# A change to a kernel

A Trainium2 kernel in Tile. Each change is traced through the code before it is run; then its result is given, and at the end why.

## The inputs

From the reference program:

~~~python
D_MODEL = 1024
BATCH = 1
SEQ = 2048
DEPTH = 2
GRID_W = 64
CTX_LEN = 256
EPS = 1e-6
ROPE_THETA = 10000.0
Q_BLOCK = 128
A_HEADS = 8
A_NOPE = 64
A_ROPE = 32
A_V = 64
A_QK = A_NOPE + A_ROPE
KV_LORA = 256
Q_LORA = 768
A_WIDTH = A_HEADS * A_V
B_HEADS = 4
B_DK = 64
B_DV = 128
B_KW = B_HEADS * B_DK
B_WIDTH = B_HEADS * B_DV
GATE_RANK = 16
GATE_TAU = 16.0
CHUNK = 64
C_HEADS = 16
C_HD = 64
C_WIDTH = C_HEADS * C_HD
WIN_ROWS = 8
WIN_COLS = 16
EVEN_SPLITS = (Q_LORA, KV_LORA, A_ROPE, A_WIDTH, B_KW, B_KW, B_WIDTH, 2 * GATE_RANK, B_WIDTH)
EVEN_IN = sum(EVEN_SPLITS)
ODD_IN = 4 * C_WIDTH
N_EVEN = (DEPTH + 1) // 2
N_ODD = DEPTH // 2
kernel_name = "hybrid_mla_gla_natten_prefix_dit"
_drawn_inputs = setup_inputs
def setup_inputs(seed: int = 0) -> dict:
    key = jax.random.key(seed)
    ks = jax.random.split(key, 23)
    D = D_MODEL
    def normal(i, shape, s=1.0):
        return s * jax.random.normal(ks[i], shape, jnp.float32)
    def gain(i, shape):
        return 1.0 + normal(i, shape, 0.05)
    return {
        "x": normal(0, (BATCH, SEQ, D)),
        "c": normal(1, (BATCH, D)),
        "ctx": normal(2, (BATCH, CTX_LEN, D)),
        "c_ctx": normal(3, (D,)),
        "norm_g": gain(4, (DEPTH, D)),
        "ada_w": normal(5, (DEPTH, D, 3 * D), 0.5 * D ** -0.5),
        "ada_b": normal(6, (DEPTH, 3 * D), 0.02),
        "ev_w_in": normal(7, (N_EVEN, D, EVEN_IN), D ** -0.5),
        "ev_q_norm": gain(8, (N_EVEN, Q_LORA)),
        "ev_w_uq": normal(9, (N_EVEN, Q_LORA, A_HEADS * A_QK), Q_LORA ** -0.5),
        "ev_kv_norm": gain(10, (N_EVEN, KV_LORA)),
        "ev_w_ukv": normal(11, (N_EVEN, KV_LORA, A_HEADS * (A_NOPE + A_V)), KV_LORA ** -0.5),
        "ev_q_gain": gain(12, (N_EVEN, A_QK)),
        "ev_k_gain": gain(13, (N_EVEN, A_QK)),
        "ev_gate_w": normal(14, (N_EVEN, 2, GATE_RANK, B_KW), GATE_RANK ** -0.5),
        "ev_gate_b": normal(15, (N_EVEN, 2, B_KW), 0.1),
        "ev_gla_norm": gain(16, (N_EVEN, B_WIDTH)),
        "ev_w_out": normal(17, (N_EVEN, A_WIDTH + B_WIDTH, D), (A_WIDTH + B_WIDTH) ** -0.5),
        "od_w_in": normal(18, (N_ODD, D, ODD_IN), D ** -0.5),
        "od_q_gain": gain(19, (N_ODD, C_HD)),
        "od_k_gain": gain(20, (N_ODD, C_HD)),
        "od_rpb": normal(21, (N_ODD, C_HEADS, 2 * WIN_ROWS - 1, 2 * WIN_COLS - 1), 0.1),
        "od_w_out": normal(22, (N_ODD, C_WIDTH, D), C_WIDTH ** -0.5),
    }
def setup_inputs(seed=0):
    import zlib
    import numpy as np
    out = dict(_drawn_inputs(seed))
    spreads = {}
    factors = {'ctx': 3.381,
     'norm_g': 4.144,
     'ada_b': 3.806,
     'ev_q_norm': 8.0,
     'ev_w_uq': 6.519,
     'ev_kv_norm': 8.0,
     'ev_q_gain': 8.0,
     'ev_k_gain': 8.0,
     'ev_gate_b': 8.0,
     'ev_gla_norm': 7.983,
     'od_q_gain': 8.0,
     'od_k_gain': 8.0,
     'od_rpb': 8.0}
    for name, (base, spread) in spreads.items():
        noise = np.random.default_rng([zlib.crc32(name.encode()), seed]).standard_normal(out[name].shape)
        drawn = base * np.exp(spread * noise) if base else spread * noise
        out[name] = jnp.asarray(drawn.astype(out[name].dtype))
    for name, factor in factors.items():
        out[name] = (out[name] * factor).astype(out[name].dtype)
    return out
~~~

## The kernel

This version passes the check below. Parts that the changes do not touch are left out, as marked.

~~~python
import numpy as np
from contextlib import ExitStack
import concourse.bacc as _bacc
import concourse.bass as bass
import concourse.tile as tile
from concourse import mybir
from concourse.bass_utils import run_bass_kernel_spmd
from concourse.masks import make_identity
F32 = mybir.dt.float32
F32R = mybir.dt.float32r
AF = mybir.ActivationFunctionType
ALU = mybir.AluOpType
AX = mybir.AxisListType
PSUM = bass.MemoryType.PSUM
P = 128
D = 1024
KD = D // P
SEQ = 2048
CTX = 256
T = SEQ + CTX
NT = T // P
NCT = CTX // P
EPS = 1e-6
A_HEADS, A_NOPE, A_ROPE, A_V = 8, 64, 32, 64
A_QK = A_NOPE + A_ROPE
# ... lines 26 to 28 left out
A_SCALE = A_QK ** -0.5
AXES = ((32, 8, 8), (64, 16, 16))
# ... lines 31 to 36 left out
def win_start(ax, q):
    n, w, _ = AXES[ax]
# ... lines 39 to 55 left out
def pieces(kind, ax, g, a, n):
    blocks, u = BLOCKS[kind][ax], AXES[ax][2]
    out = []
    for p in range(n):
# ... lines 60 to 62 left out
        else:
            out.append([p, i, 1])
    return out
class Kern:
    def __init__(self, tc, nc, ins, scr):
        self.tc, self.nc, self.i, self.scr = tc, nc, ins, scr
        self.n = 0
        self.ahead, self.calls, self.chain, self.marks = [], 0, None, {}
    def pool(self, es, name, bufs=1, space=None, **kw):
        if space is None:
            return es.enter_context(self.tc.tile_pool(name=name, bufs=bufs, **kw))
        return es.enter_context(self.tc.tile_pool(name=name, bufs=bufs, space=space, **kw))
    def tl(self, pool, shape, tag, dt=F32, bufs=None):
        self.n += 1
        kw = {} if bufs is None else {"bufs": bufs}
        return pool.tile(shape, dt, tag=tag, name=f"{tag}_{self.n}", **kw)
    def act(self, out, in_, func=AF.Copy, **kw):
        return self.nc.scalar.activation(out, in_, func, **kw)
    def load(self, out, in_):
        with self.tc.issue_after(self.chain.ins) if self.chain else ExitStack():
            self.chain = self.nc.sync.dma_start(out, in_)
        return self.chain
    def mm3(self, out, lhs, rhs, ks, start=True, stop=True):
        lh, ll = lhs
        rh, rl = rhs
        n = len(ks)
        for j, k in enumerate(ks):
            self.nc.tensor.matmul(out, lh(k), rh(k), start=start and j == 0, stop=False)
            self.nc.tensor.matmul(out, lh(k), rl(k), start=False, stop=False)
            self.nc.tensor.matmul(out, ll(k), rh(k), start=False, stop=stop and j == n - 1)
    def mm3_steps(self, out, lhs, rhs, ks):
        lh, ll = lhs
        rh, rl = rhs
        n = len(ks)
        for j, k in enumerate(ks):
            self.nc.tensor.matmul(out, lh(k), rh(k), start=j == 0, stop=False)
            self.nc.tensor.matmul(out, lh(k), rl(k), start=False, stop=False)
            yield self.nc.tensor.matmul(out, ll(k), rh(k), start=False, stop=j == n - 1)
    def weave(self, main, side, ratio, lag, head=0):
        due, done, over = -float(head * ratio), [], 0.0
        while True:
            with ExitStack() as es:
                n = len(done) - lag - 1 + int(over)
                if n >= 0:
                    es.enter_context(self.tc.issue_after(done[min(n, len(done) - 1)].ins))
                if next(main, self) is self:
                    break
            self.pump()
            due += ratio
            while due >= 1:
                due -= 1
                r = next(side, None)
                if r is None:
                    over += 1
                else:
                    done.append(r)
        for _ in side:
            pass
    def pump(self):
        self.calls += 1
        while self.ahead and self.calls % 4 == 0:
            with ExitStack() as es:
                for x in self.marks.values():
                    es.enter_context(self.tc.issue_after(x.ins))
                r = next(self.ahead[0], self)
            if r is not self:
                break
            self.ahead.pop(0)
    def drain(self):
        while self.ahead:
            for _ in self.ahead.pop(0):
                pass
    @staticmethod
    def cells(tiles, js, keep=lambda t, j: True, edge=2):
        n = len(tiles)
        groups = [tiles[:edge]] + [[t] for t in tiles[edge : n - edge]] + [tiles[n - edge :]]
        return [(t, j) for g in groups for j in js for t in g if keep(t, j)]
    def pair_steps(self, ps, blk, w):
        hi, lo = self.ring
        wh, wl = w
        for n in range(2):
            c = slice((blk + n) * P, (blk + n) * P + P)
            o = ps[:, n * 256 : n * 256 + 256].rearrange("p (a t) -> p a t", a=2)
            for j, k in enumerate(range(KD)):
                self.nc.tensor.matmul(o, wh(k)[:, c], hi[:, :, k, :], start=j == 0, stop=False)
                self.nc.tensor.matmul(o, wh(k)[:, c], lo[:, :, k, :], start=False, stop=False)
                mm = self.nc.tensor.matmul(o, wl(k)[:, c], hi[:, :, k, :], start=False, stop=j == KD - 1)
                if j % 2:
                    yield mm
    def stream(self, cells, hT, cell, prep, done=None):
        last, of = {}, lambda t: t if isinstance(t, tuple) else (t,)
        for n, (t, j) in enumerate(cells):
            last["j", j] = n
            for x in of(t):
                last["t", x] = n
        tiles = list(dict.fromkeys(x for t, _ in cells for x in of(t)))
        for t in tiles[: self.hbufs]:
            if t not in hT:
                hT[t] = prep(t)
        for n, (t, j) in enumerate(cells):
            yield from cell(t, j)
            if last["j", j] == n and done:
                done(j)
            for x in of(t):
                i = tiles.index(x) + self.hbufs
                if last["t", x] == n and i < len(tiles):
                    del hT[x]
                    hT[tiles[i]] = prep(tiles[i])
    def rpow(self, out, in_, mul, add):
        g = self.nc.gpsimd
        g.tensor_scalar(out=out, in0=in_, scalar1=mul, scalar2=add, op0=ALU.mult, op1=ALU.add)
        shp = list(out.shape)
        self.power = g.tensor_tensor(out=out, in0=out, in1=self.mhalf[:, : shp[1]], op=ALU.pow)
    def consts(self, es):
        nc = self.nc
        self.cp = self.pool(es, "const")
        cp = self.cp
        self.ident = self.tl(cp, [P, P], "ident")
        make_identity(nc, self.ident[:])
        self.mtwos = self.tl(cp, [P, 64], "mtwos")
        nc.gpsimd.memset(self.mtwos[:], -2.0)
        self.mhalf = self.tl(cp, [P, 8], "mhalf")
        nc.gpsimd.memset(self.mhalf[:], -0.5)
        self.ng = self.tl(cp, [P, 2, KD], "ng")
        nc.sync.dma_start(self.ng[:], self.i["norm_g"])
        self.modA = [self.tl(cp, [P, KD, 2], f"modA{l}") for l in range(2)]
        self.modB = [self.tl(cp, [P, KD, 2], f"modB{l}") for l in range(2)]
        self.condT = self.tl(cp, [P, KD, 2], "condT")
        cond = self.tl(cp, [P, KD, 2], "cond")
        nc.sync.dma_start(cond[:], self.i["cond"])
        th = self.tl(cp, [P, KD, 2], "condth")
        self.act(th[:], cond[:], AF.Tanh, scale=0.5)
        nc.vector.scalar_tensor_tensor(out=th[:], in0=th[:], scalar=1.0, in1=cond[:], op0=ALU.add, op1=ALU.mult)
        nc.vector.tensor_scalar(out=self.condT[:], in0=th[:], scalar1=0.5, scalar2=None, op0=ALU.mult)
        self.pick = self.tl(cp, [P, 2, 2], "pick")
        nc.gpsimd.memset(self.pick[:], 0.0)
        for c in range(2):
            nc.gpsimd.memset(self.pick[:, c, c : c + 1], 1.0)
        self.gates = self.scr("gates", (2, 2, D), F32)
        self.H = self.scr("H", (2, NT, P, D), F32)
    def ada_first(self, sp, pp, tags):
        nc = self.nc
        bias = self.tl(sp, [P, 2, KD], "adabc", bufs=1)
        nc.sync.dma_start(bias[:], self.i["ada_bc"])
        wide = self.tl(sp, [P, KD, 64], "cond64", bufs=1)
        nc.gpsimd.memset(wide[:], 0.0)
        nc.vector.tensor_copy(wide[:, :, :2], self.condT[:])
        sel = self.tl(sp, [P, 2], "adasel", bufs=1)
        nc.vector.tensor_tensor(out=sel[:], in0=self.ident[:, :2], in1=self.ident[:, 64:66], op=ALU.add)
        for n, b in enumerate((0, 2, 1, 3)):
            ps = self.tl(pp, [P, 512], tags[0], bufs=2)
            for hf in range(2):
                w = self.tl(sp, [P, 4, 512], "adaw", bufs=8)
                nc.sync.dma_start(w[:], self.i["ada_w"][0, :, b, hf * 4 : hf * 4 + 4, :])
                for k in range(4):
                    r = slice((k % 2) * 64, (k % 2) * 64 + 64)
                    nc.tensor.matmul(ps[r, :], wide[:, hf * 4 + k, :], w[:, k, :], start=hf == 0 and k < 2, stop=hf == 1 and k > 1)
            row = self.tl(sp, [P, 512], "adarow", bufs=2)
            self.act(row[:], ps[:])
            pt = self.tl(pp, [P, 512], tags[1], bufs=2)
            p3 = pt[:, :8].rearrange("p (j c) -> p j c", j=4)
            for j in range(4):
                nc.tensor.matmul(p3[:, j, :], row[:, j * P : j * P + P], sel[:], start=True, stop=True)
            s = slice((b % 2) * 4, (b % 2) * 4 + 4)
            col = lambda v: v.unsqueeze(2).to_broadcast([P, 4, 2])
# ... lines 228 to 279 left out
    def prep(self, l, t, src, pp, tag):
        return self.modulate(l, t, *self.transposed(t, src, pp, tag))
    def transposed(self, t, src, pp, tag, xp=None):
# ... lines 283 to 290 left out
        ps = [self.tl(pp, [P, 4, P], tag[0], bufs=tag[1]) for _ in range(2)]
# ... lines 292 to 307 left out
    def reload(self, l, t):
        nc, sp = self.nc, self.prp
        x = self.tl(sp, [P, D], "x", bufs=1)
        nc.sync.dma_start(x[:], self.H[l, t])
        h = x[:].rearrange("p (k t) -> p k t", k=KD)
        hi, lo = self.slots(t)
        self.act(hi, h)
        nc.vector.tensor_tensor(out=lo, in0=h, in1=hi, op=ALU.subtract)
        return hi, lo
    def split_w(self, *a, **kw):
        d = {}
        for _ in self.split_steps(d, 0, *a, **kw):
            pass
        return d[0]
    def split_steps(self, dst, key, wp, src, K, cols, tag, step, rows=None, stage=None, place=None):
        nc = self.nc
        sp, bufs, width = stage or (self.prp, self.wbufs, cols)
        if place is None:
            place = [self.tl(wp, [P, K, cols], tag + z, F32R, bufs=1) for z in "hl"]
        hi, lo = dst[key] = place
        for k0 in range(0, K, step):
            s = slice(k0, min(k0 + step, K))
            for c0 in range(0, cols, width):
                c = slice(c0, c0 + width)
                w = self.tl(sp, [P, s.stop - k0, width], "wraw", bufs=bufs)
                self.wload = nc.sync.dma_start(w[:], src[:, s, c])
# ... lines 334 to 343 left out
    def even_latent(self, ws, wrest, kept):
        nc, tc = self.nc, self.tc
        self.QT = self.scr("QT", (A_HEADS, 2, A_QK + 1, T), F32)
        self.KT = self.scr("KT", (A_HEADS, 2, A_QK + 1, T), F32)
        self.Vn = self.scr("Vn", (P, NT, 512), F32)
        self.Un = self.scr("Un", (NT, P, 1568), F32)
        with ExitStack() as es:
            pp = self.pool(es, "epA", bufs=2, space=PSUM, reuse_waits="tile")
            px = ("px", 2)
            hT, lat, nat, win = {}, {}, {}, {}
            with ExitStack() as es2:
# ... lines 355 to 357 left out
                hT[0] = self.modulate(0, 0, *rows)
                hi, lo = win[0] = [self.tl(ws, [P, KD, LAT_CHUNK], "W0" + z, F32R, bufs=1) for z in "hl"]
# ... lines 360 to 366 left out
            wp = self.pool(es, "ewA", side="left", reuse_waits="tile")
            sp = self.pool(es, "esA", bufs=2, side="left", reuse_waits="tile")
            hT[1] = self.prep(0, 1, self.i["xin"], pp, px)
            for j in (1, 2):
                win[j] = self.split_w(ws, self.i["w_lat"][:, j], KD, LAT_CHUNK, f"W{j}", 2)
            behind = self.wload
            vec = self.tl(wp, [P, 8], "lnorm")
            nc.sync.dma_start(vec[:], self.i["lat_norm"])
            qkg = self.tl(wp, [P, 4], "qkg")
            nc.sync.dma_start(qkg[:], self.i["qk_gain_col"])
            gr = self.tl(wp, [P, 2, 32], "grow")
            nc.sync.dma_start(gr[:], self.i["qk_gain_row"].partition_broadcast(P))
            wuq = self.split_w(ws, self.i["w_uq"], 6, 768, "WU", 1, rows=vec[:, 0:6])
            wkv = self.split_w(wp, self.i["w_ukv"], 2, 1024, "wkv", 1, rows=vec[:, 6:8])
            ct = self.tl(wp, [P, 16, 32], "cosT")
            sn = self.tl(wp, [P, 16, 32], "sinT")
# ... lines 383 to 386 left out
            for o in range(0, T, Q_LORA):
                nc.sync.dma_start(self.KT[:, 0, A_QK, o : o + Q_LORA], one[:8])
            def gemm(*ts):
                us = {}
                for j in range(3):
                    for t in ts:
                        hi, lo = hT[t]
                        ps = self.tl(pp, [P, LAT_CHUNK], "gm", bufs=2)
                        wh, wl = win[j]
# ... lines 396 to 400 left out
                for t in ts:
                    parts = hT.pop(t)
# ... lines 403 to 432 left out
            def up(t):
# ... lines 434 to 445 left out
                qn = self.tl(sp, [P, A_HEADS, A_QK], "qn")
                kn = self.tl(sp, [P, A_HEADS, A_QK], "kn")
                vn = self.tl(sp, [P, 8, 64], "vn", bufs=1)
                sk = self.tl(sp, [P, 2, 8], "sqk")
                for h2 in range(2):
                    ps = self.tl(pp, [P, 4, A_QK], "up")
# ... lines 452 to 469 left out
                sq3 = sq[:].rearrange("p (h d) -> p h d", h=8)
                self.act(sq3, qn[:], AF.Square)
                nc.vector.tensor_reduce(out=sk[:, 0, :], in_=sq3, axis=AX.X, op=ALU.add)
                self.rpow(sk[:, 0, :], sk[:, 0, :], 1.0 / A_QK, EPS)
                nc.vector.tensor_tensor(out=qn[:], in0=qn[:], in1=sk[:, 0, :].unsqueeze(2).to_broadcast([P, 8, A_QK]), op=ALU.mult)
                sq = self.tl(sp, [P, Q_LORA], "sql", bufs=1)
                sq3 = sq[:, :512].rearrange("p (h d) -> p h d", h=8)
                self.act(sq3, kn[:, :, :64], AF.Square)
                nc.vector.tensor_reduce(out=sk[:, 1, :], in_=sq3, axis=AX.X, op=ALU.add)
                nc.vector.tensor_scalar(out=sk[:, 1, :], in0=sk[:, 1, :], scalar1=ss[:, 2:3], scalar2=None, op0=ALU.add)
                self.rpow(sk[:, 1, :], sk[:, 1, :], 1.0 / A_QK, EPS)
                rk = sk[:, 1, :].unsqueeze(2)
                nc.vector.tensor_tensor(out=kn[:, :, :64], in0=kn[:, :, :64], in1=rk.to_broadcast([P, 8, 64]), op=ALU.mult)
                nc.gpsimd.tensor_tensor(out=kn[:, :, 64:], in0=kr.unsqueeze(1).to_broadcast([P, 8, 32]), in1=rk.to_broadcast([P, 8, 32]), op=ALU.mult)
                if t >= NCT:
                    rope(qn[:, :, 64:], qn[:, :, 64:], 0, t, A_HEADS)
                nat[t] = (qn, kn)
            def fin(t):
                qn, kn = nat.pop(t)
                both = [(0, qn, self.QT), (1, kn, self.KT)]
                for z, src, dst in both[::-1] if t == NT - 1 else both:
                    col = 2 * z + (0 if t < NCT else 1)
                    for h2 in range(2):
                        ps = self.tl(pp, [P, 4, P], "px" if z and t == NT - 1 else "tp")
                        for j in range(4):
                            nc.tensor.transpose(ps[:A_QK, j, :], src[:, h2 * 4 + j, :], self.ident[:])
                        if z and t == NT - 1:
                            hl = self.tl(sp, [P, 8, P], ("lth", "ltl")[h2], F32R, bufs=1)[:].rearrange("p (j s) t -> p j s t", s=2)
                        else:
                            hl = self.tl(sp, [P, 4, 2, P], "qkhl", F32R, bufs=2)
                        hi, lo = hl[:A_QK, :, 0, :], hl[:A_QK, :, 1, :]
                        self.act(hi, ps[:A_QK], AF.Copy, scale=qkg[:A_QK, col : col + 1])
                        nc.vector.scalar_tensor_tensor(out=lo, in0=ps[:A_QK], scalar=qkg[:A_QK, col : col + 1],
                                                       in1=hi, op0=ALU.mult, op1=ALU.subtract)
                        nc.sync.dma_start(
                            dst[h2 * 4 : h2 * 4 + 4, :, :A_QK, t * P : t * P + P].rearrange("h s d t -> d (h s) t"),
                            hl[:A_QK].rearrange("d h s t -> d (h s) t").bitcast(F32))
            ada = self.ada_steps([(0, 4), (0, 5)] + [(1, b) for b in range(6)], sp, pp, "tp")
            spare = []
            def first(t, j):
                if not spare:
                    x = self.tl(sp, [P, LAT_COLS], "u", bufs=2)
                    spare.extend(x[:, n * LAT_CHUNK : (n + 1) * LAT_CHUNK] for n in range(3))
                (hi, lo), (wh, wl) = kept[t], wrest[j]
                ps = self.tl(pp, [P, LAT_CHUNK], "gm", bufs=2)
                self.mm3(ps[:], (lambda k: hi[:, k, :], lambda k: lo[:, k, :]),
                         (lambda k: wh[:, k, :], lambda k: wl[:, k, :]), range(KD))
                u = spare.pop(0)
                self.act(u, ps[:])
                nc.scalar.dma_start(self.Un[t, :, (j - 2) * LAT_CHUNK : (j - 1) * LAT_CHUNK], u)
            ahead = (_ for j in (2, 3, 4) for _ in self.rest_steps(wrest, j, ws, f"W{j - 2}"))
            for s in range(NT + 2):
                if 0 < s < NT - 1:
                    with tc.issue_after(behind.ins) if s == 1 else ExitStack():
                        hT[s + 1] = self.prep(0, s + 1, self.i["xin"], pp, px)
                if s == 0:
                    gemm(0, 1)
                elif 1 < s < NT:
                    gemm(s)
                for _ in range((s > 1) + (s in (6, 10))):
                    with tc.issue_after(self.xload.ins):
                        next(ada, None)
                for f, d in ((up, 1), (fin, 2)):
                    if s >= NT - 1:
                        for _ in zip(range(3), ahead):
                            pass
# ... lines 536 to 541 stand in the diff
    def rest_steps(self, dst, j, wp, tag):
        o, w = sum(self.REST[:j]), self.REST[j]
        src = self.i["w_rest"][:, KD * o : KD * (o + w)].rearrange("p (k c) -> p k c", k=KD)
        return self.split_steps(dst, j, wp, src, KD, w, tag, 2)
    def even_rest(self, ws, win, hT):
        nc = self.nc
        self.zaT = self.scr("zaT", (4, P, T), F32)
        with ExitStack() as es:
            wp = self.pool(es, "ewB", side="left", reuse_waits="tile")
            sp = self.pool(es, "esB", bufs=2, side="left", reuse_waits="tile")
            pp = self.pool(es, "epB", bufs=2, space=PSUM, reuse_waits="tile")
            self.ahead += [self.rest_steps(win, 0, ws, "WU"), self.rest_steps(win, 1, wp, "wr1")]
            def gated(t, j):
                wh, wl = win[j]
                for b in (0, 2):
                    ps = self.tl(pp, [P, 512], "gm")
                    yield from self.pair_steps(ps, b, (lambda k: wh[:, k, :], lambda k: wl[:, k, :]))
                    u = self.tl(sp, [P, 512], "u", bufs=4)
                    gate(u, ps)
                    nc.gpsimd.dma_start(self.zaT[b : b + 2, :, t[0] * P : t[0] * P + 256].rearrange("j p t -> p j t"),
                                        u[:].rearrange("p (j t) -> p j t", j=2))
            def gate(u, ps):
                self.last_tanh = self.act(u[:], ps[:], AF.Tanh, scale=0.5)
                nc.vector.scalar_tensor_tensor(out=u[:], in0=u[:], scalar=1.0, in1=ps[:], op0=ALU.add, op1=ALU.mult)
            def cell(t, j):
                if j == 0:
                    yield from gated(t, j)
                    return
                hi, lo = hT[t]
                wh, wl = win[j]
                w = self.REST[j]
                ps = self.tl(pp, [P, 512], "gm")
                yield from self.mm3_steps(ps[:, :w], (lambda k: hi[:, k, :], lambda k: lo[:, k, :]),
                                          (lambda k: wh[:, k, :], lambda k: wl[:, k, :]), range(KD))
                u = self.tl(sp, [P, 512], "u", bufs=4)
                if j == 1:
                    gate(u, ps)
                    nc.gpsimd.dma_start(self.Un[t, :, 1056:], u[:])
                else:
                    self.act(u[:, :w], ps[:, :w])
                    nc.gpsimd.dma_start(self.Un[t, :, (j - 2) * 352 : (j - 1) * 352], u[:, :352])
            cells = []
# ... lines 584 to 590 stand in the diff
                    cells += [(t + 1, j) for j in (2, 3, 4, 1)] + [(both, 0)] + [(t, j) for j in (2, 3, 4, 1)]
# ... lines 592 to 606 stand in the diff
                            ps = self.tl(pp, [P, 512], "mx", bufs=6)
                            mm = nc.tensor.matmul(ps[:, :w], q[:A_QK, (t % 6) * P : (t % 6) * P + P], k[:A_QK, k0 : k0 + w], start=True, stop=True)
                            nc.vector.tensor_reduce(out=m[:, t, n : n + 1], in_=ps[:, :w], axis=AX.X, op=ALU.max)
                            yield mm
                        if t == 3 and post:
                            yield post()
                    mc = self.tl(sp, [P, NT], "mc", bufs=1)
                    nc.vector.tensor_reduce(out=mc[:], in_=m[:], axis=AX.X, op=ALU.max)
                    def post(h=h, mc=mc):
                        ps = self.tl(pp, [P, 512], "mx", bufs=6)
                        mm = nc.tensor.transpose(ps[:NT, :P], mc[:], self.ident[:])
                        r = self.tl(sp, [P, P], "mr", F32R, bufs=1)
                        self.act(r[:NT], ps[:NT, :P], AF.Copy, scale=-1.0)
                        nc.gpsimd.dma_start(self.QT[h, 0, A_QK].rearrange("(t p) -> t p", p=P), r[:NT].bitcast(F32))
                        return mm
                yield post()
            self.weave(gemms, maxes(), 1.06, 30, 32)
    @staticmethod
    def back_order():
        return list(range(NCT - 1, -1, -1)) + list(range(NT - 1, NCT - 1, -1))
    def gla(self, gp, gs, g1, gd, pp, tag):
        nc = self.nc
        g = nc.gpsimd
        H = 4
        self.gQ = self.scr("gQ", (NT, P, 512), F32)
        self.gO = self.scr("gO", (NT, P, 512), F32)
        self.gE = self.scr("gE", (NT, 2, 3, 512), F32)
        raw = self.tl(gs, [P, 512], "ge")
        nc.sync.dma_start(raw[:97], self.i["gate_w"])
        gw = self.tl(g1, [98, 512], "gw", F32R, bufs=1)
        self.act(gw[:97], raw[:97])
        nc.sync.dma_start(gw[97:98].bitcast(F32), gw[96:97].bitcast(F32))
        nc.vector.tensor_tensor(out=gw[64:97], in0=raw[64:97], in1=gw[64:97], op=ALU.subtract)
        tri = self.tl(g1, [P, 4, P], "tri", bufs=1)
        nc.sync.dma_start(tri[:], self.i["tri"])
        trr = self.tl(gp, [P, 2, P], "trr", F32R, bufs=1)
        self.act(trr[:], tri[:, :2, :])
        gn = self.tl(gp, [P, 4], "gn")
        nc.sync.dma_start(gn[:], self.i["gla_norm"])
        g.tensor_scalar(out=gn[:], in0=gn[:], scalar1=0.5, scalar2=None, op0=ALU.mult)
        rT = [self.tl(gp, [98, P], f"rT{j}", F32R) for j in range(2)]
        for r in rT:
            g.memset(r[96:98, :].bitcast(F32), 1.0)
        Dl = [self.tl(gd, [P, H, P], f"D{c}") for c in range(NT)]
        fac = [self.tl(gp, [P, 4, H], f"fac{c}") for c in range(NT)]
        bank = lambda: self.tl(pp, [P, 512], tag, bufs=2)
        z4 = lambda a: a.rearrange("p (h z d) -> p h z d", z=2, h=H)
        def front(c):
            ps = bank()
            u3 = self.tl(gs, [P, 3, 32], "gu3")
            nc.sync.dma_start(u3[:], self.Un[c, :, 1024:1056].unsqueeze(1).to_broadcast([P, 3, 32]))
            nc.tensor.transpose(ps[:96, :P], u3[:].rearrange("p n d -> p (n d)"), self.ident[:])
            r = rT[c % 2]
            self.act(r[:96, :], ps[:96, :P])
            nc.vector.tensor_tensor(out=r[32:64, :], in0=ps[32:64, :P], in1=r[32:64, :], op=ALU.subtract)
            yield
            lg = bank()
            nc.tensor.matmul(lg[:], r[:], gw[:], start=True, stop=True)
            e = self.tl(gs, [P, 512], "ge")
            self.act(e[:], lg[:], AF.Abs)
            self.act(e[:], e[:], AF.Exp, scale=-1.0)
            self.act(e[:], e[:], AF.Ln, bias=1.0)
            nc.vector.scalar_tensor_tensor(out=e[:], in0=lg[:], scalar=0.0, in1=e[:], op0=ALU.min, op1=ALU.subtract)
            nc.sync.dma_start(self.gE[c, :, 2], e[0::127])
            G = self.tl(g1, [P, 512], "gG", F32R, bufs=1)
# ... lines 672 to 687 left out
            tiles[c] = qt, kt
            yield
        def back(c):
            qt, kt = tiles.pop(c)
# ... lines 692 to 716 left out
            for h in range(H):
                for z in (1, 0):
                    with self.tc.issue_after(mm.ins) if mm else ExitStack():
# ... lines 720 to 741 left out
        tiles, inputs = {}, {}
# ... lines 743 to 765 left out
        scan(list(range(NT)), slice(0, 64), nc.gpsimd, "gsf")
# ... lines 767 to 825 left out
    def even_attention(self, ap, pp, hook):
        nc = self.nc
        blocks = [(0, CTX, [0, 1])] + [(CTX + 512 * b, 512, list(range(NT))) for b in range(4)]
        TT = NT // 3
        W = TT * P
        ring = [self.tl(ap, [P, 2, W], f"akh{n}", F32R, bufs=1) for n in range(4)]
        self.att_free = ring[0]
        for kh in ring:
            nc.gpsimd.memset(kh[A_QK : A_QK + 1].bitcast(F32), 1.0)
# ... lines 835 to 837 left out
        def keys(j, p):
            K[j, p] = kh = ring[(3 * j + p) % 4]
            for a, b in parts(j, p):
                nc.sync.dma_start(kh[:A_QK, :, a:b].bitcast(F32),
                                  self.KT[2 * j : 2 * j + 2, 0, :A_QK, p * W + a : p * W + b].rearrange("h p t -> p h t"))
                yield
        def low(j, p):
            L[j, p] = kl = self.tl(ap, [P, 2, W], "akl", F32R, bufs=3)
            for a, b in parts(j, p):
                nc.sync.dma_start(kl[:A_QK, :, a:b].bitcast(F32),
                                  self.KT[2 * j : 2 * j + 2, 1, :A_QK, p * W + a : p * W + b].rearrange("h p t -> p h t"))
# ... lines 849 to 854 left out
        def load(*gens):
            for g in gens:
                for _ in g:
                    pass
        def queries(j, q0, w):
            q = self.tl(ap, [P, 4, w], "aq" if w == 512 else "aqc", F32R, bufs=2 if w == 512 else 1)
            nc.sync.dma_start(q[:A_QK, :, :].bitcast(F32), self.QT[2 * j : 2 * j + 2, :, :A_QK, q0 : q0 + w].rearrange("h z p t -> p (h z) t"))
            self.qload = nc.sync.dma_start(q[A_QK : A_QK + 1, 0::2, :].bitcast(F32),
                                           self.QT[2 * j : 2 * j + 2, 0, A_QK : A_QK + 1, q0 : q0 + w].rearrange("h p t -> p h t"))
            return q, self.qload
        pend, late, O = [], [], {}
        def tail(j, nb, n, kt, pts):
# ... lines 867 to 872 left out
            if n == len(kts) - 1:
                late.append([1, j, nb])
        def end(j, nb):
            q0, w, _ = blocks[nb]
# ... lines 877 to 885 left out
        early, sums, first = {}, {}, {}
        for j in range(4):
            if j == 0:
                early[0], _ = queries(0, 0, CTX)
# ... lines 890 to 892 left out
                early[1], _ = queries(0, CTX, 512)
# ... lines 894 to 899 left out
            for nb, (q0, w, kts) in enumerate(blocks):
# ... lines 901 to 904 left out
                if j < 3 and nb in (2, 3):
                    with self.tc.issue_after(last.ins):
# ... lines 907 to 909 left out
                def add(n, pts):
                    for i in range(2):
                        if n == 0:
                            first[i] = pts[i]
                        else:
                            a = first[i] if n == 1 else acc[i]
                            self.add = nc.vector.tensor_tensor(out=acc[i][:, :w], in0=a[:, :w], in1=pts[i][:, :w], op=ALU.add)
                for n, kt in enumerate(kts):
# ... lines 918 to 920 left out
                    for i in range(2):
                        qh, ql = Q[:, 2 * i, :], Q[:, 2 * i + 1, :]
                        ps = self.tl(pp, [P, 512], "st", bufs=3)
                        nc.tensor.matmul(ps[:, :w], kh[: A_QK + 1, i, kq], qh[: A_QK + 1, :w], start=True, stop=False)
                        nc.tensor.matmul(ps[:, :w], kh[:A_QK, i, kq], ql[:A_QK, :w], start=False, stop=False)
                        mm = nc.tensor.matmul(ps[:, :w], kl[:A_QK, i, kq], qh[:A_QK, :w], start=False, stop=True)
                        pt = self.tl(ap, [P, 512], "apt", bufs=14)
                        ex = self.act(pt[:, :w], ps[:, :w], AF.Exp, scale=A_SCALE)
                        pts.append(pt)
# ... lines 930 to 932 left out
                    pend.append((j, nb, n, kt, pts))
                    with self.tc.issue_after(mm.ins):
                        if len(pend) == 6:
                            step_late()
                            for _ in range(4):
# ... lines 938 to 946 left out
    def ln_exp(self, after, es):
        with self.tc.issue_after(after.ins):
            r = self.nc.scalar.preload_act_table_set("natural_log_exp_and_others")
        es.enter_context(self.tc.issue_after(r.ins))
    def even_mix(self, e1, win, hT):
# ... lines 952 to 954 left out
        with ExitStack() as es:
            with ExitStack() as esa:
# ... lines 957 to 965 left out
                def hook(mm, ex):
                    count[0] += 1
                    if count[0] >= 174 and count[0] % 4 == 2:
                        with self.tc.issue_after(mm.ins), self.tc.issue_after(ex.ins), self.tc.issue_after(self.add.ins):
# ... lines 970 to 990 left out
                def later():
                    ws = weights()
                    for _ in range(6):
                        next(ws)
                        yield
                    for n, _ in enumerate(second):
                        if n % 2 and n < 18:
                            next(ws)
                        yield
                    esg.close()
                    ld.append(self.pool(es, "woX", bufs=2, side="right", reuse_waits="tile"))
                    for _ in ws:
# ... lines 1003 to 1007 left out
                for n, last in enumerate(att):
                    if n == 18:
                        for _ in slow:
                            pass
                        ld = ld[0]
                        with self.tc.issue_after(self.qload.ins):
                            gate = self.gate_load(0, 1, self.att_free[:].rearrange("p i w -> p (i w)")[:, :D].bitcast(F32))
                        for t, tag in zip(range(NCT), (("gl", 2), ("st", 3))):
# ... lines 1016 to 1022 left out
                            early.append(self.project_steps(hi, lo, x, gate, w, lambda tag=tag: self.tl(pp, [P, 512], tag[0], bufs=tag[1]),
                                                            lambda: self.tl(ap, [P, 512], "rc", bufs=2), self.x1[t * P : t * P + P, :]))
                    elif n == 19:
                        self.project_split(again[0][:], *again[1:])
                        with self.tc.issue_after(last.ins):
                            for _ in range(3):
                                mm = next(early[0])
                        break
                with self.tc.issue_after(mm.ins):
                    for _ in att:
                        pass
                with self.tc.issue_after(self.den.ins):
                    for steps in early:
                        for _ in steps:
                            pass
# ... lines 1038 to 1041 left out
            ws = [self.pool(e1, "owS", side="left", reuse_waits="tile")]
            self.todo = [2, 3]
            def ahead():
                yield from self.od_steps(win, ws)
                for t in range(2):
                    hT[t] = self.prep(1, t, self.x1, pp, ("pj", 4))
# ... lines 1048 to 1050 left out
            self.project(0, self.RT, [(t, t) for t in range(NCT, NT)], self.i["xin"], self.x1, w, sp, pp, ld, pre, gate, ahead=ahead())
        ws.append(self.pool(e1, "owT", side="left", reuse_waits="tile"))
        return ws
# ... lines 1054 to 1082 left out
    def project(self, l, RT, tiles, xsrc, dst, w, sp, pp, ld, pre, gate, z=None, ahead=iter(())):
        for t, o in tiles:
# ... lines 1085 to 1087 left out
            for _ in self.project_steps(hi, lo, x, gate[0], w, lambda: self.tl(pp, [P, 512], "pj", bufs=4),
                                        lambda: self.tl(sp if z is None else ld, [P, 512], "py"), dst[o * P : o * P + P, :]):
                pass
            next(ahead, None)
    OD_PLACE = {2: 0, 3: 1, 0: 2, 1: 3, 4: 0, 5: 1, 6: 2, 7: 3}
    def od_steps(self, dst, ws):
        nc, todo, raw, k = self.nc, self.todo, [], KD
        def split(w, parts, pool, n, k):
            hi, lo = parts
            lo.append(self.tl(pool, [P, 512], f"w{n}l{k}", F32R, bufs=1))
            self.act(hi[:, k, :], w[:])
            nc.vector.tensor_tensor(out=lo[k][:], in0=w[:], in1=hi[:, k, :], op=ALU.subtract)
        while raw or todo or k < KD:
            for i in range(2):
                if raw and (len(raw) >= 4 or k == KD and not todo):
                    split(*raw.pop(0))
                if k == KD and todo:
                    j, k = todo.pop(0), 0
                    n = self.OD_PLACE[j]
                    pool = ws[n // 2]
                    dst[j] = self.tl(pool, [P, KD, 512], f"w{n}h", F32R, bufs=1), []
                if k < KD:
                    w = self.tl(pool, [P, 512], f"w{n}l{k + 1}", bufs=1) if k < KD - 1 else self.tl(self.prp, [P, 512], "wraw", bufs=3)
                    nc.sync.dma_start(w[:], self.i["w_od"][:, j, k])
                    raw.append((w, dst[j], pool, n, k))
                    k += 1
            yield
    def od_ahead(self, dst, ws, *js):
        self.todo += js
        if not self.ahead:
            self.ahead.append(self.od_steps(dst, ws))
    def odd_qk(self, ws, win, hT):
# ... lines 1120 to 1126 left out
        with ExitStack() as es:
# ... lines 1128 to 1132 left out
            self.od_ahead(win, ws, 0, 1)
            pend, kt, out_k = [], {}, []
            def gated(t, j):
                wh, wl = win[j]
                for b in (0, 2):
                    ps = self.tl(pp, [P, 512], "gm", bufs=3)
                    for n, _ in enumerate(self.pair_steps(ps, b, (lambda k: wh[:, k, :], lambda k: wl[k][:]))):
                        if n == 4 and pend:
                            fin(*pend.pop(0))
                        if n % 4 == 1 and out_k:
                            with self.tc.issue_after(self.power.ins):
# ... lines 1144 to 1149 left out
            def cell(t, j):
# ... lines 1151 to 1153 left out
                hi, lo = hT[t]
                wh, wl = win[j]
# ... lines 1156 to 1158 left out
                for n, _ in enumerate(steps):
                    if n == 5 and pend and (len(pend) > 1 or j == 4):
                        fin(*pend.pop(0))
                    if n % 4 == 1 and out_k:
                        with self.tc.issue_after(self.power.ins):
# ... lines 1164 to 1178 left out
                pend.append((t, j, n))
# ... lines 1180 to 1218 left out
            done = lambda j: j in nxt and self.od_ahead(win, ws, nxt[j])
            cells = self.cells(list(range(NT)), (2, 3, 0, 1), lambda t, j: j > 1 or t >= NCT)[:-8]
            for j in (0, 1, 2, 3, 6, 4):
                cells += [((NT - 2, NT - 1), j)] if j == 6 else [(t, j) for t in (NT - 2, NT - 1)]
            for _ in self.stream(cells, hT, cell, lambda t: self.prep(1, t, self.x1, pp, ("px", 2)), done):
# ... lines 1224 to 1244 left out
    def odd_vz(self, ws, win, hT):
        nc = self.nc
        self.M1 = self.scr("M1", (16, SEQ), F32)
        NR, NC = (len(b) for b in BLOCKS["q"])
        with ExitStack() as es:
# ... lines 1250 to 1254 left out
            def cell(t, j):
                wh, wl = win[j]
# ... lines 1257 to 1265 left out
                hi, lo = hT[t]
# ... lines 1267 to 1335 left out
            cells = [((NT - 1, NT - 2), 7), (NT - 1, 5), (NT - 2, 5)]
            for t in range(NT - 4, 0, -2):
                cells += [(t + 1, 4), (t + 1, 5), ((t, t + 1), 6), ((t, t + 1), 7), (t, 4), (t, 5)]
            cells += [(t, j) for j in (4, 5) for t in (1, 0)]
            gemms = self.stream(cells, hT, cell, lambda t: self.reload(1, t))
            self.weave(gemms, maxes(), 0.57, 15)
    def odd_attention(self, out, right, left, wout):
        nc = self.nc
        self.RT1 = self.scr("RT1", (KD, P, SEQ), F32)
        NR, NC = (len(b) for b in BLOCKS["k"])
        with ExitStack() as es:
# ... lines 1347 to 1351 left out
            for g in range(4):
                steps += [("l", 4 * g + c) for c in range(4)]
                if g < 2:
                    steps.append(("c", g + 2))
# ... lines 1356 to 1370 left out
            def keys(j, c0, w, pool, tag):
# ... lines 1372 to 1374 left out
                ones[tag].append(k2)
# ... lines 1376 to 1417 left out
            def tail(n, pts, j, V, O, acc):
                g, c = divmod(n, 4)
                (r0, nr), (c0, w) = rect("k", g, c)
                done = {7: [0], 11: [1], 15: [2, 3]}.get(n, [])
                for bb in range(r0 // 8, (r0 + nr - 1) // 8 + 1):
                    a0, a1 = max(r0, bb * 8), min(r0 + nr, bb * 8 + 8)
                    for i in range(2):
                        mm = nc.tensor.matmul(O[bb][i * 64 : i * 64 + 64, a0 - bb * 8 : a1 - bb * 8, c0 : c0 + w],
                                              V[:, NCT + n, i * 64 : i * 64 + 64], pts[:, i, a0 - r0 : a1 - r0, :],
                                              start=False, stop=bb in done, skip_group_check=True)
# ... lines 1428 to 1431 left out
                late.extend([2, bb, j, O, acc] for bb in done)
# ... lines 1433 to 1476 left out
            first = self.tl(qa, [P, SEQ], "q10", bufs=2)[:, : NR * NC]
            mask(tabs[0], load_mask(first.rearrange("p (r c) -> p r c", r=NR)))
            kt.append(chunk(0, 0))
            V[0] = values(0)
            kt.append(chunk(0, 1))
# ... lines 1482 to 1501 left out
            for j in range(8):
                OA[j] = {}, {}
                for s, (kind, n) in enumerate(steps):
                    g, c = divmod(n, 4)
                    if j < 7:
# ... lines 1507 to 1517 left out
                        elif s == 10:
                            with self.tc.issue_after(self.psum.ins):
# ... lines 1520 to 1523 left out
                    if s in CHUNK and (j, s) not in ((0, 0), (7, 16)):
                        kt.append(chunk(j + (s == 16), CHUNK[s]))
# ... lines 1526 to 1554 left out
                    pend.append((tail_ctx if kind == "c" else tail, n, pts, j, V[j], *OA[j]))
                    if j == 7 and s > 3:
                        with self.tc.issue_after(ex.ins):
                            next(out_s, None)
                    if j == 7 and n == 11:
                        z0, r0 = [exps([P, KD, P]) for _ in range(2)]
# ... lines 1561 to 1563 left out
                    elif j == 7 and n == 12:
# ... lines 1565 to 1568 left out
                        hi0, lo0 = [exps([P, KD, P], F32R) for _ in range(2)]
                        self.project_split(r0[:, most_k, :], hi0[:, most_k, :], lo0[:, most_k, :])
                    if len(pend) == 6:
                        with self.tc.issue_after(mm.ins):
                            flush(4)
            for _ in out_s:
                pass
# ... lines 1576 to 1583 left out
            def ready(z, r, x, parts=None):
                nc.gpsimd.tensor_tensor(out=r[:], in0=r[:], in1=z[:], op=ALU.mult)
                hi, lo = parts or [exps([P, KD, P], F32R) for _ in range(2)]
# ... lines 1587 to 1589 left out
            first = steps_of(0, hi0, lo0, x0)
            got = {o: fetch(o) for o in (1, 2)}
            with self.tc.issue_after(mm.ins):
                for _ in range(6):
                    mm = next(first)
            with self.tc.issue_after(mm.ins):
                mm = flush(4)
            with self.tc.issue_after(mm.ins):
                for mm in first:
                    pass
            with self.tc.issue_after(mm.ins):
# ... lines 1601 to 1604 left out
            for o in range(1, NT - NCT):
# ... lines 1606 to 1609 left out
                for _ in steps_of(o, *got.pop(o)):
                    pass
                got[o + 1] = nxt
    def odd_tail(self, out):
        with ExitStack() as es:
            kcp, va, qb0, vb, tb, lp, ta, qa, kp, qb1 = [self.pool(es, "oa" + n, bufs=2, side="right", reuse_waits="tile")
                                                         for n in ("KC", "VA", "QB", "VB", "TB", "L", "TA", "QA", "KT", "QC")]
            left = self.pool(es, "wpX", side="left", reuse_waits="tile")
            self.odd_attention(out, (kcp, (va, vb), qa, (qb0, qb1), kp, (ta, tb), lp), left, {})
    def build(self, es, out):
        self.consts(es)
        with ExitStack() as e0:
            self.prep_pool(e0, "prp0", "right", 2, 2)
            ws = self.pool(e0, "ewS", side="left", reuse_waits="tile")
            win, hT = {}, {}
            self.even_latent(ws, win, hT)
            self.even_rest(ws, win, hT)
        with ExitStack() as e1:
            win, hT = {}, {}
            ws = self.even_mix(e1, win, hT)
            self.odd_qk(ws, win, hT)
            self.odd_vz(ws, win, hT)
        self.odd_tail(out)
def layout(I):
# ... lines 1634 to 1680 left out
    for kind in "kq":
        off, bad = [], []
        for ax, (_, w, u) in enumerate(AXES):
            start = lambda p: np.array([win_start(ax, x) for x in p.ravel()]).reshape(p.shape)
            at = np.array([p for _, p in BLOCKS[kind][ax]])[None, :]
            own = np.array([g * u for g, _ in BLOCKS[kind][ax]])[None, :] + np.arange(u)[:, None]
            k, q = (own, at) if kind == "k" else (at, own)
            off.append(np.clip(k - q + w - 1, 0, 2 * w - 2))
            bad.append(np.where((k >= start(q)) & (k < start(q) + w), 0, -1e30) * np.ones(off[ax].shape))
# ... lines 1690 to 1699 left out
def kernel(**inputs):
    arrays = layout({k: np.asarray(v) for k, v in inputs.items()})
    nc = _bacc.Bacc("TRN2", target_bir_lowering=False, num_devices=1)
    ins = {k: nc.dram_tensor(k, v.shape, mybir.dt.from_np(v.dtype), kind="ExternalInput").ap() for k, v in arrays.items()}
    out = nc.dram_tensor("out_0_dram", (1, SEQ, D), F32, kind="ExternalOutput").ap()
    with tile.TileContext(nc, schedule_with_timeline_sim=True) as tc:
        scr = lambda name, shape, dt: nc.dram_tensor(name, shape, dt, kind="Internal").ap()
        with ExitStack() as es:
            Kern(tc, nc, ins, scr).build(es, out[0])
    r = run_bass_kernel_spmd(nc, [arrays], core_ids=[0])
    return r.results[0]["out_0_dram"]
~~~

## The check

Each version is built for the chip and then run in the instruction-level simulator with its race detector on. The run must end, and the outputs must be finite and agree with the reference within bounds. A version can fail by a data race, a semaphore race, a deadlock, NaN or inf, wrong values, a read of memory that it has not written, or a refusal by the build. The simulator fills memory that was never written with NaN and refuses most reads of bytes that still belong to an earlier tile. Tile gives a tile its slot at its first write; tiles of one tag take their slots in the order in which the code first writes them, while other ready work may be reordered; a deadlock over slots is found when the kernel is built. The race detector takes semaphore waits and drains, with what follows from them, as order. Queue order serves between TensorE's matmuls and transposes, except in the row-tile case below; on another engine it does not order a compute instruction's write after an earlier compute instruction's read, whatever the distance. It also counts as data races, when nothing orders them, two engines on one PSUM bank and 32-partition quadrant, reads included; two matmuls from different row tiles of one tiling mode into one bank and quadrant; and two Pool instructions in which different Q7 cores both read or both write the same 16 partitions, the cores being counted from each operand's start partition. A wait on an engine's compute instruction covers its earlier compute instructions. Most reads of SBUF or PSUM bytes last written under another tensor's name are refused, padding included.

## Change 1, to the kernel above

~~~diff
--- before.py
+++ after.py
@@ -536,6 +536,8 @@
                         if f == fin and s >= NT:
                             first(NT - 1, s - NT + 2)
                             first(NT - 2, s - NT + 2)
+                            if s > NT:
+                                first(NT - 1, 4)
                     if 0 <= s - d < NT:
                         f(s - d)
     REST = [512, 512, 352, 352, 352]
@@ -584,7 +586,7 @@
             for t in range(NT - 2, -1, -2):
                 both = (t, t + 1)
                 if t == NT - 2:
-                    cells += [(t + 1, 4), (t, 4), (both, 0), (t + 1, 1), (t, 1)]
+                    cells += [(t, 4), (both, 0), (t + 1, 1), (t, 1)]
                 elif t == 0:
                     cells += [(x, j) for j in (2, 3, 4) for x in (1, 0)] + [(both, 0), (1, 1), (0, 1)]
                 else:
@@ -592,15 +594,19 @@
             gemms = self.stream(cells, hT, cell, lambda t: self.reload(0, t))
             def maxes():
                 post = None
+                self.drain()
+                behind = self.wload
                 for h in range(A_HEADS):
                     k = self.tl(sp, [P, T], "mk", F32R, bufs=2)
-                    nc.sync.dma_start(k[:A_QK].bitcast(F32), self.KT[h, 0, :A_QK])
+                    with self.tc.issue_after(behind.ins):
+                        nc.sync.dma_start(k[:A_QK].bitcast(F32), self.KT[h, 0, :A_QK])
                     m = self.tl(sp, [P, NT, 5], "mm")
                     nc.vector.memset(m[:], -3e38)
                     for t in range(NT):
                         if t % 6 == 0:
                             q = self.tl(sp, [P, 768], "mq", F32R)
-                            nc.sync.dma_start(q[:A_QK].bitcast(F32), self.QT[h, 0, :A_QK, t * P : t * P + 768])
+                            with self.tc.issue_after(behind.ins):
+                                nc.sync.dma_start(q[:A_QK].bitcast(F32), self.QT[h, 0, :A_QK, t * P : t * P + 768])
                         lim = CTX if t < NCT else T
                         for n, k0 in enumerate(range(0, lim, 512)):
                             w = min(512, lim - k0)
~~~

### Trace

1. Hunks in order.
   - Hunk 1, `even_latent`: at s = NT+1 = 19 it adds `first(NT - 1, 4)`. That touches `wrest[4]` (tags W2h/W2l), PSUM tag "gm", the "u" pieces in `spare`, and Un[17, :, 704:1056].
   - Hunk 2, `even_rest`: the cell (17, 4) leaves the head of the list.
   - Hunk 3, `maxes`: `self.drain()` and `behind = self.wload` run at its first step.
   - Hunks 3 and 4: the "mk" and "mq" loads are issued after `behind`.

2. Does `first(17, 4)` find its weights? `ahead` is built for j = 2, 3, 4, each KD/2 = 4 chunks of two k. `zip(range(3), ahead)` runs twice per s from s = 17. By fin at s = 18, 12 steps are taken, so W2 is complete. The call comes at s = 19. `REST[4]` is 352, matching the [P, 352] "gm" tile, and the target is columns 704 to 1056, exactly what the removed cell wrote.

3. Are pieces left in `spare`? Calls in order are (17,2), (16,2), (17,4 only later), (17,3), (16,3), (17,4). Five pieces come from two "u" tiles of three each. The fourth call already opened the second tile, so no new allocation appears. `kept[17]` is read by the call just before it, so it is present.

4. When are the even_rest weights written, relative to the shorter cell list? `self.ahead += [self.rest_steps(win, 0, ws, "WU"), self.rest_steps(win, 1, wp, "wr1")]` advances only through `pump`, one step when `self.calls % 4 == 0`. `weave` calls `pump` after each main step. `calls` starts at 0, and the printed lines call `pump` nowhere before this.

5. Count for the old list. `mm3_steps` yields 8 times per cell, so (17,4) and (16,4) take 16 calls. Steps at calls 4, 8, 12, 16 write win[0] k = 0..7. `gated` then yields 2 blocks × 2 × 4 = 16, calls 17 to 32, with win[1] steps at 20, 24, 28, 32. Then (17,1) begins at 33. The old order exactly meets the pump, which supports one yield per two-k chunk (the yield line itself is left out).

6. Count for the new list. (16,4) takes calls 1 to 8, and pump has traced two chunks, k = 0..3 of win[0]. `gated` begins at main step 9, with `pair_steps` using two k per yield: step 9 reads k = 0,1; step 10 reads k = 2,3; step 11 reads `wh(k)` for k = 4,5. The third chunk is traced only after call 12. So step 11's matmuls precede, in the code, any write of those bytes of the new WU tile.

7. Does the added `self.drain()` close this? `maxes` is the side generator with ratio 1.06 and head 32: due starts at −33.92, and 1.06n − 33.92 reaches 1 at n = 33. The drain therefore runs after main step 33, far behind step 11. A write traced after a read is ordered behind it, so it cannot supply that read. The WU slot in `ws` previously held `wuq`, under another tile's name, so the bytes read are that tile's. This is on every schedule, since tracing fixes the dependence.

8. Same question for win[1]: (17,1) now starts at step 25. Its chunks are traced at calls 20, 24, 28, 32, so k = 0..3 exist. Step 25 reads k = 0, but the one-k-per-step reads reach k = 4 at step 29, just after call 28 supplies k = 4,5. k = 6 is read at step 31, before call 32. That is a second premature read.

9. Does the changed tile order matter in `stream`? Old `tiles` began 17, 16, 15, 14; new begins 16, 17, 15, 14. With a two-tile ring, (17,1) ends tile 17 and now fetches index 1+2, tile 14. `slots` is left out, but `pair_steps` maps a = 0 to the even tile of `both`, written to `t[0]*P`. Tile 14 would then land over tile 16, which (16,1) still reads. That gives finite wrong gate values in Un[16, :, 1056:], a later fault.

10. Do the `mk`/`mq` waits make a cycle? `behind` is the last "wraw" load, traced earlier on the same SP queue. Its edge points backward in the trace and none of its slot waits needs a key load. No cycle appears from the printed lines.

11. Weighing: the read of win[0] k = 4,5 at main step 11 comes first and holds on every schedule. The tile-order fault and the win[1] read follow. The forecast is a refused read of bytes still belonging to another tile.

Verdict before the run: it reads memory that it has not written, or goes out of bounds (chance of passing: 4 in 100).

### Result

The version read memory that it had not written, or went out of bounds.

~~~text
RuntimeError: Attempt to read data for sbuf tensor WUh_854_5685 (id: 563) accessed memory that's potentially conflicting with
  - WUh_65_314 (line 78, 
~~~

## Trying a fix

Step 6 found it: `WUh_854` is the new `win[0]` tile, read for k = 4, 5 while the bytes still belong to `WUh_65`, the `wuq` tile. Two chunks must be traced beforehand. Steps 8 and 9 name two further slips, mended here too.

~~~diff
--- before.py
+++ after.py
@@ -538,5 +538,5 @@
                             first(NT - 2, s - NT + 2)
                             if s > NT:
-                                first(NT - 1, 4)
+                                first(NT - 2, 4)
                     if 0 <= s - d < NT:
                         f(s - d)
@@ -554,4 +554,6 @@
             pp = self.pool(es, "epB", bufs=2, space=PSUM, reuse_waits="tile")
             self.ahead += [self.rest_steps(win, 0, ws, "WU"), self.rest_steps(win, 1, wp, "wr1")]
+            for _ in range(2):
+                next(self.ahead[0])
             def gated(t, j):
                 wh, wl = win[j]
@@ -587,5 +589,5 @@
                 both = (t, t + 1)
                 if t == NT - 2:
-                    cells += [(t, 4), (both, 0), (t + 1, 1), (t, 1)]
+                    cells += [(t + 1, 4), (both, 0), (t + 1, 1), (t, 1)]
                 elif t == 0:
                     cells += [(x, j) for j in (2, 3, 4) for x in (1, 0)] + [(both, 0), (1, 1), (0, 1)]
~~~

Two early chunks replace the two pump calls lost with the removed cell: `win[0]` is complete by call 8 and `win[1]` by call 24, before their readers at steps 9 and 25. Moving (16, 4) instead of (17, 4) ahead restores tile order 17, 16, 15, 14, so no ring half is overwritten early. The left-out yield and slot lines, and waits of the key loads, remain a modest risk. Chance of passing: 86 in 100.

The patched version passed the check.

The run confirms the three edits together, none alone; it was not run on a chip. The patch cures the read: the chunks of `win[0]` are traced by call 8, those of `win[1]` by call 24. It gives up weaving two WU chunks between the steps of the cells, and tile 16's column 4 moves ahead in place of tile 17's. By the same count, tracing all of WU beforehand should also serve. The tile-order edit guesses at the left-out `slots`.

## Why change 1 failed

The rule is the message's and the stated check's: most reads of bytes of an earlier tile under a new tile's name are refused, these matmuls' reads among them, and a write traced after a read cannot supply it. Before the change the second column-4 cell protected these lines: `gated` began at step 17, after the four pump calls that trace the WU chunks.

A chip would be harmed too: by the code's order, the matmul would take leftover bytes as gate weights.

The trace in hindsight. The forecast was right, by the real cause; step 6 decided it. False in step 1: "Hunks 3 and 4"; the diff has three hunks, and both load edits are in the third. False in step 3: "`kept[17]` is read by the call just before it"; that call is `first(16, 3)`, which reads `kept[16]`, and `kept[17]` was read one call earlier. Too wide in step 4: "advances only through `pump`"; the `self.drain()` that the change adds advances the same generators, as step 7 takes into account. The failing run settles only the WU read; the message names the tiles, and k = 4, 5 comes from the count. Step 8's `win[1]` read recounts correctly, but no run reached it; the patched version has those chunks at calls 12 to 24, before step 25. Step 9's tile order recounts correctly, but the overwrite of tile 16 is only likely, since it rests on the left-out `slots`; the patched version restores 17, 16, 15 by keeping a cell of tile 17 first. Chunk-per-yield also rests on left-out lines. Step 10's finding of no cycle is borne out by the patched version, which keeps those waits.

To carry over. When a cell is removed from a list whose steps also pace a prefetch generator, recount at which step each weight chunk is traced and at which step it is first read, and check whether the fetch order derived from that list has changed.
